# A change to a kernel

A Trainium2 kernel in raw Bass. Each change is traced through the code before it is run; then its result is given, and at the end why.

## The inputs

From the reference program:

~~~python
D_MODEL = 1024
BATCH = 1
SEQ = 512
DEPTH = 2
GRID_W = 64
CTX_LEN = 256
N_MIXERS = 2
N_LAYERS_A = (DEPTH + N_MIXERS - 1) // N_MIXERS
N_LAYERS_B = DEPTH // N_MIXERS
N_MOD = 6
NORM_EPS = 1e-6
CHUNK = 128
GMLP_WIDTH = 2 * D_MODEL
GMLP_GROUP_CH = 128
GMLP_GROUPS = GMLP_WIDTH // GMLP_GROUP_CH
LN_EPS = 1e-5
RWKV_HEAD = 64
RWKV_HEADS = D_MODEL // RWKV_HEAD
DECAY_LORA = 64
AAA_LORA = 64
GATE_LORA = 160
GN_EPS = 64e-5
N_DIR = 2
N_GROUPS = 4
EXPERTS_PER_GROUP = 8
N_EXPERTS = N_GROUPS * EXPERTS_PER_GROUP
EXPERT_HIDDEN = 512
TOP_K = 2
MOE_BLOCK = 128
HEAD_DIM = 64
BLOCK = 128
A_HEADS = 8
A_KV_HEADS = 2
A_WINDOW = 128
B_HEADS = 8
B_CONFIGS = ((128, 1), (512, 4), (2048, 16))
NUM_BUCKETS = 32
MAX_DISTANCE = 2048
C_HEADS = 16
C_Q_RANK = 256
C_KV_RANK = 128
C_NOPE = 64
C_ROPE = 32
C_V = 64
ROPE_THETA = 10000.0
EPS = 1e-6
A_WIDTH = A_HEADS * HEAD_DIM
A_KV_WIDTH = A_KV_HEADS * HEAD_DIM
B_WIDTH = B_HEADS * HEAD_DIM
AB_WIDTH = A_WIDTH + B_WIDTH
def setup_inputs(seed=0):
    out = dict(first_inputs(seed))
    for name, value in second_inputs(seed + 1).items():
        if name != "x":
            out[name + "_2"] = value
    return out
def setup_inputs(seed=0):
    import zlib
    import numpy as np
    out = dict(_drawn_inputs(seed))
    spreads = {}
    factors = {'ga_b_in': 4.689,
     'ga_ln_g': 3.171,
     'ga_ln_b': 8.0,
     'ga_b_out': 4.057,
     'rw_w1': 6.46,
     'rw_w2': 7.443,
     'rw_a1': 2.755,
     'rw_k_k': 2.849,
     'rw_ln_g': 2.81,
     'rw_ln_b': 8.0,
     'moe_b_grp': 4.407,
     'moe_b_exp': 7.235,
     'norm_w_2': 8.0,
     'ab_sinks_2': 8.0,
     'c_q_norm_2': 8.0,
     'c_kv_norm_2': 8.0,
     'final_norm_2': 2.817}
    for name, (base, spread) in spreads.items():
        noise = np.random.default_rng([zlib.crc32(name.encode()), seed]).standard_normal(out[name].shape)
        drawn = base * np.exp(spread * noise) if base else spread * noise
        out[name] = jnp.asarray(drawn.astype(out[name].dtype))
    for name, factor in factors.items():
        out[name] = (out[name] * factor).astype(out[name].dtype)
    return out
~~~

## The kernel

This version passes the check below. Parts that the changes do not touch are left out, as marked.

~~~python
from contextlib import ExitStack, contextmanager
import numpy as np
import concourse.bass as bass
from concourse import mybir
P = 128
F32 = mybir.dt.float32
I32 = mybir.dt.int32
U32 = mybir.dt.uint32
ALU = mybir.AluOpType
ACT = mybir.ActivationFunctionType
AX = mybir.AxisListType.X
D = 1024
KD = D // P
T = 512
TC = 256
NT = T // P
NTA = (T + TC) // P
# ... lines 18 to 22 left out
HALF = 512
ROWS = 32
CAP = 3 * ROWS
@contextmanager
def signals(nc, names, soft=None):
    soft = soft or {}
    with ExitStack() as held:
        sems = [soft[n] if n in soft else held.enter_context(nc.semaphore(n)) for n in names.split()]
        hard = [s for n, s in zip(names.split(), sems) if n not in soft]
        yield sems
        with nc.Block() as block:
            @block.sync
            def _(sp):
                for s in hard:
                    sp.sem_clear(s)
            if len(hard) < len(sems):
                @block.gpsimd
                def _(pool):
                    pool.dma_reset()
                    for n in names.split():
                        if n in soft:
                            pool.sem_clear(soft[n])
# ... lines 45 to 55 left out
    return bass.AP(tensor=ap.tensor, offset=ap.offset + offset, ap=[[0, parts], [1, n]])
# ... lines 57 to 65 left out
    return side_by_side({"ident": i == j, "before": i < j, "ones": np.ones((P, P)), "iota": np.tile(np.arange(P), (P, 1)),
                         "caps": np.tile(CAP + ROWS * np.arange(21), (P, 1)), "tokens": i[:, :NTA] + P * j[:, :NTA]})
def scan_constants():
    i, j = np.meshgrid(np.arange(P), np.arange(P), indexing="ij")
    at, to = np.meshgrid(np.arange(P) % CHUNK, np.arange(CHUNK), indexing="ij")
# ... lines 71 to 76 left out
    while size <= CHUNK:
        quarter = (at // size == to // size) & (at % size >= size // 2) & (to % size < size // 2)
        turned = (at // size == to // size) & (to % size >= size // 2) & (at % size < size // 2)
# ... lines 80 to 84 left out
CHUNK = 64
# ... lines 86 to 90 left out
class Core:
    def __init__(self, nc, held, ins):
        self.nc, self.ins = nc, ins
        sb = lambda name, shape, dt=F32: held.enter_context(nc.sbuf_tensor(name, shape, dt))
        self.x = sb("x_tokens", [P, NTA, D])
        self.const = sb("const_cols", [P, CONST.shape[1]])
        self.ps = held.enter_context(nc.psum_tensor("banks", [P, 8, HALF], F32))
        self.calls = 0
        self.soft = {n: held.enter_context(nc.semaphore(n)) for n in
                     "cols_in params_in pos_in x_in x_in0 x_in1 y_out y_out0 y_out1 back_in0 back_in1".split()}
        self.y_rows = nc.dram_tensor("y_rows", [E * CAP + blocks_beyond(NTA) * ROWS, D], F32, kind="Internal").ap()
        self.mods = nc.dram_tensor("mods", [2, 2, NMOD, D], F32, kind="Internal").ap()
    def c(self, name, parts=P):
        at, n = WHERE[name]
        return self.const[0:parts, at:at + n]
# ... lines 106 to 110 left out
    return bass.AP(tensor=ins["ada_b"].tensor, offset=ins["ada_b"].offset + (layer * NMOD + m0) * D + j * QW, ap=[[0, 2], [D, m1 - m0], [1, QW]])
def load_start(core, c_cols):
    nc, ins = core.nc, core.ins
    FIRST = 2
    with ExitStack() as held:
        sb = lambda name, shape, dt=F32: held.enter_context(nc.sbuf_tensor(name, shape, dt))
# ... lines 117 to 120 left out
        sems = held.enter_context(signals(nc, "c_in const_in x_loaded silu_done c_turned c_ready cleared bias_in w_in0 w_in1 product added scaled stored dve_chain"))
# ... lines 122 to 177 left out
def norm_turn(core, tiles, gains, shifts, eps, hT, keep=None, loads=None, router=None):
# ... lines 179 to 182 left out
    tag = core.calls
    srcs = list({name(row): row for row in gains + shifts if row is not None}.values())
    place = {name(row): k for k, row in enumerate(srcs)}
# ... lines 186 to 193 stand in the diff
        spread_in, squared, rooted, rstd_ready, scaled, h_ready, turned, moved_low, moved_high, chain_s, act_s = sems
        if keep is not None:
            keep, kept = keep
        with nc.Block() as block:
            @block.sync
            def _(sp):
                for k, (ap, at) in enumerate(srcs):
                    sp.dma_start(spread[:, k, :], rows(ap, at, D)).then_inc(spread_in, 16)
                if loads is not None:
                    loads(sp)
            @block.scalar
            def _(act):
                chain = Chain(act, act_s)
                for j, t in enumerate(tiles):
                    chain(act.activation(junk[:, :], core.x[:, t, :], ACT.Square, accum_out=ss[:, j:j + 1]))
                act.sem_inc(squared, 1)
                act.wait_ge(rooted, 1)
                act.activation(rs[:, :], ss[:, :], ACT.Sqrt).then_inc(rstd_ready, 1)
# ... lines 212 to 218 stand in the diff
            @block.vector
            def _(dve):
                chain = Chain(dve, chain_s)
# ... lines 222 to 224 left out
                chain(dve.reciprocal(rs[:, :], rs[:, :]))
                dve.wait_ge(spread_in, 16 * len(srcs))
                def evacuate(j):
                    dve.wait_ge(turned, 2 * j + 1)
# ... lines 229 to 243 stand in the diff
                evacuate(n - 1)
            @block.tensor
            def _(pe):
                def logits(j):
                    wr, router_in = router
                    if j == 0:
                        pe.wait_ge(router_in, 64)
# ... lines 251 to 253 left out
                    for k in range(KD):
                        pe.matmul(core.ps[:, LOGITS, t * ROUTER:(t + 1) * ROUTER], hT[:, k, t * P:(t + 1) * P], wr[:, k, :], start=k == 0, stop=k == KD - 1)
                for j in range(n):
                    pe.wait_ge(h_ready, j + 1)
                    if j >= 2:
                        pe.wait_ge(moved_low, j - 1)
                        pe.wait_ge(moved_high, j - 1)
# ... lines 261 to 267 stand in the diff
                if router is not None:
                    logits(n - 1)
def mod_row(core, layer, stream, m):
    return (core.mods, ((layer * 2 + stream) * NMOD + m) * D)
def gmlp(core, hT, c_cols):
# ... lines 273 to 279 left out
    with ExitStack() as held:
        sb = lambda name, shape, dt=F32: held.enter_context(nc.sbuf_tensor(name, shape, dt))
# ... lines 282 to 295 left out
        REST = [(0, m) for m in range(2, NMOD)] + [(1, m) for m in range(NMOD)]
        WS_BANKS = (6, 7, 0, 1)
        SLOTS, UNIT, BEGIN = 4, 2, 2
# ... lines 299 to 306 left out
        sems = held.enter_context(signals(nc, "consts_in ln_g_in ln_b_in cols_in w0_in w1_in v_sum v_biased v_done u_sum u_done ws_turned ws_ready dve_chain varied rooted zeros_set y_cleared mod_cleared mod_bias_in ada_in0 ada_in1 ada_in2 ada_in3 ada_used mod_added mod_scaled mod_stored", core.soft))
# ... lines 308 to 314 left out
        with nc.Block() as block:
            @block.sync
            def _(sp):
# ... lines 318 to 323 left out
                def load_ada(u):
                    layer, m = REST[u // (KD // UNIT)]
# ... lines 326 to 342 left out
                for layer, m0, n0, n1 in ((0, 2, 0, NMOD - 2), (1, 0, NMOD - 2, len(REST))):
                    for j in range(STRIPS):
                        sp.dma_start(core.mods[layer][:, m0:NMOD, j * QW:(j + 1) * QW], mod[strip_rows(j), n0:n1, :]).then_inc(mod_stored, 16)
# ... lines 346 to 351 left out
            def _(pool):
# ... lines 353 to 356 left out
                beyond = core.y_rows[E * CAP:, :].rearrange("r (q c) -> (r q) c", c=HALF // 2).rearrange("(n p) c -> p n c", p=P)
                pool.dma_start(beyond, zeros[:, :].unsqueeze(1).to_broadcast([P, beyond.shape[1], HALF // 2])).then_inc(y_cleared, 16)
                pool.wait_ge(y_cleared, 16)
            @block.tensor
            def _(pe):
# ... lines 362 to 385 left out
                for g in range(KW):
                    pe.transpose(core.ps[:, WS_BANKS[g // 4], (g % 4) * P:(g % 4 + 1) * P], ws[:, g, :], core.c("ident")).then_inc(ws_turned, 1)
# ... lines 388 to 478 left out
        sems = held.enter_context(signals(nc, "mixed multiplied wo_in0 wo_in1 out_sum added rows_in dve_chain2"))
# ... lines 480 to 536 left out
                        last.then_inc(out_sum, 1)
E = 32
EG = 8
NG = 4
# ... lines 541 to 546 stand in the diff
    tl = nt * P
    nb = E + blocks_beyond(nt) + 1
    with ExitStack() as held:
# ... lines 550 to 556 stand in the diff
        home = sb("row_of_choice", [P, 2, nt], U32)
        beyond = sb("blocks_beyond", [P, blocks_beyond(nt) + 2], I32)
        xb = sb("x_rows_beyond", [ROWS, D])
        gate_src = ins["moe_w_gate"][layer].rearrange("e (k p) f -> e p k f", p=P)
        up_src = ins["moe_w_up"][layer].rearrange("e (k p) f -> e p k f", p=P)
# ... lines 562 to 570 stand in the diff
                sp.dma_start(wr[:, :, NG:], ins["moe_w_exp"][layer].rearrange("(k p) n -> p k n", p=P)).then_inc(router_in, 16)
# ... lines 572 to 588 stand in the diff
    with ExitStack() as held:
        sb = lambda name, shape, dt=F32: held.enter_context(nc.sbuf_tensor(f"{name}_{layer}", shape, dt))
        logits = sb("router_logits", [P, nt, ROUTER])
# ... lines 592 to 609 left out
        s = held.enter_context(signals(nc, "dve_chain shifted exp_done second exp2_done chosen placed spread tabled"))
        chain_s, shifted, exp_done, second, exp2_done, chosen, placed, spread, tabled = s
        iota, caps, tokens = core.c("iota"), core.c("caps"), core.c("tokens")
        per = lambda ap, n: ap.unsqueeze(2).to_broadcast([P, nt, n])
        over = lambda ap, n: ap.unsqueeze(1).to_broadcast([P, nt, n])
        flat = lambda ap: ap.rearrange("p a t -> p (a t)")
# ... lines 616 to 623 stand in the diff
                sums = core.ps[:, 1, 0:(nt + 1) * E].rearrange("p (t e) -> p t e", e=E)
                pe.matmul(core.ps[:, 1, 0:(nt + 1) * E], core.c("before"), both[:, :, :].rearrange("p t e -> p (t e)"), start=True, stop=False)
                for u in range(nt):
                    last = pe.matmul(sums[:, u + 1:, :], core.c("ones"), both[:, u, :].unsqueeze(1).to_broadcast([P, nt - u, E]), start=False, stop=u == nt - 1)
                last.then_inc(placed, 1)
                pe.wait_ge(spread, 1)
                for n in range(2 * nt):
                    last = pe.matmul(core.ps[0:CAP, 2, 0:nb], lane_hot[:, n, :], token_at[:, n, :], start=n == 0, stop=n == 2 * nt - 1)
# ... lines 632 to 639 left out
            def _(dve):
# ... lines 641 to 679 left out
                where, moved, blk, first, got, row = (slot[:, n, :] for n in range(6))
# ... lines 681 to 698 left out
                last.then_inc(spread, 1)
                dve.tensor_tensor(owner[:, :, :], whole.unsqueeze(1).to_broadcast([P, nbb + 1, E]), iota[:, 0:nbb + 1].unsqueeze(2).to_broadcast([P, nbb + 1, E]), ALU.is_le)
                dve.scalar_tensor_tensor(back[:, :], got, float(-E), first, ALU.add, ALU.mult)
                dve.tensor_copy(beyond[:, 0:1], whole[:, E - 1:E])
                do(dve.scalar_tensor_tensor(row, got, float(CAP), row, ALU.mult, ALU.add))
                dve.tensor_reduce(owners[:, :], owner[:, :, :], AX, ALU.add)
                do(dve.scalar_tensor_tensor(row, back[:, :], float(ROWS - CAP), row, ALU.mult, ALU.add))
                dve.tensor_copy(flat(home[:, :, :]), row)
# ... lines 707 to 713 stand in the diff
    GROUPS, QUARTERS = CAP // ROWS, P // ROWS
    FQ, DQ = F // QUARTERS, D // QUARTERS
    y_blocks = y_rows[0:E * CAP, :].rearrange("(b g l) (q c) -> b q l g c", g=GROUPS, l=ROWS, q=QUARTERS)
    with ExitStack() as held:
        sb = lambda name, shape, dt=F32: held.enter_context(nc.sbuf_tensor(f"{name}_{layer}", shape, dt))
# ... lines 719 to 722 left out
        hT = sb("hidden_turned", [P, GROUPS, P])
        ys = sb("y_out_rows", [P, 2, GROUPS, DQ])
        s = held.enter_context(signals(nc, "x_in0 x_in1 x_turned x_low x_high gu_sum silu_done h_ready h_turned hT_ready y_sum y_low y_high y_out0 y_out1 x_in", core.soft))
        x_in0, x_in1, x_turned, x_low, x_high, gu_sum, silu_done, h_ready, h_turned, hT_ready, y_sum, y_low, y_high, y_out0, y_out1, x_beyond = s
        x_in, y_out = [x_in0, x_in1], [y_out0, y_out1]
        strip = lambda j: slice(ROWS * j, ROWS * (j + 1))
        with nc.Block() as block:
            @block.sync
# ... lines 731 to 745 stand in the diff
            def _(pool):
                def gather(e):
                    pool.indirect_dma_start(xs[:, e % 2, :], None, h_rows, bass.IndirectOffsetOnAxis(ap=index[0:CAP, e:e + 1].bitcast(U32), axis=0)).then_inc(x_in[e % 2], 16)
                gather(0)
                gather(1)
                for e in range(E):
# ... lines 752 to 759 left out
                    if e + 2 == E:
                        pool.indirect_dma_start(xb[:, :], None, h_rows, bass.IndirectOffsetOnAxis(ap=index[0:ROWS, E:E + 1].bitcast(U32), axis=0)).then_inc(x_beyond, 16)
# ... lines 762 to 765 left out
            def _(pe):
                def turn_x(e):
# ... lines 768 to 771 left out
                    for k in range(KD):
                        last = pe.transpose(ps[:, X_LOW + k // 4, (k % 4) * CAP:(k % 4 + 1) * CAP], xs[:, e % 2, k * P:(k + 1) * P], core.c("ident", CAP)[:, 0:CAP])
                    last.then_inc(x_turned, 1)
                def gate_up(e, g):
                    if e:
                        pe.wait_ge(h_ready, GROUPS * (e - 1) + g + 1)
# ... lines 778 to 784 stand in the diff
                    if e or g:
                        pe.wait_ge(hT_ready, GROUPS * e + g)
                    pe.transpose(ps[:, H, g * P:(g + 1) * P], h[:, g, :], core.c("ident")).then_inc(h_turned, 1)
                def down(e, g):
                    pe.wait_ge(hT_ready, GROUPS * e + g + 1)
# ... lines 790 to 793 left out
                    for k in range(KF):
                        for j in range(QUARTERS):
                            last = pe.matmul(ps[strip(j), Y + g // 2, (g % 2) * DQ:(g % 2 + 1) * DQ], hT[:, g, strip(k)], wd[:, e % 2, k, j * DQ:(j + 1) * DQ],
                                             start=k == 0, stop=k == KF - 1)
                    if g:
                        last.then_inc(y_sum, 1)
                turn_x(0)
                for e in range(E):
# ... lines 802 to 809 stand in the diff
                    gate_up(e, 2)
                    turn_h(e, 1)
                    if e + 1 < E:
                        turn_x(e + 1)
                    turn_h(e, 2)
                    pe.wait_ge(down_in[r], 16 * (e // 2 + 1))
                    for g in range(GROUPS):
                        down(e, g)
            @block.scalar
            def _(act):
                def move_x(e):
                    act.wait_ge(x_turned, e + 1)
                    if e >= 2:
                        act.wait_ge(gu_sum, GROUPS * (e - 1))
                    act.activation(xT[:, e % 2, 4:8, :].rearrange("p k c -> p (k c)"), ps[:, X_HIGH, 0:4 * CAP], ACT.Copy).then_inc(x_high, 1)
                move_x(0)
                for e in range(E):
                    for g in range(GROUPS):
                        act.wait_ge(gu_sum, GROUPS * e + g + 1)
                        if e:
                            act.wait_ge(h_ready, GROUPS * (e - 1) + g + 1)
                        act.activation(sg[:, g, :], ps[:, GU + g, 0:FQ], ACT.Silu).then_inc(silu_done, 1)
# ... lines 832 to 838 left out
            def _(dve):
                def move_x(e):
                    dve.wait_ge(x_turned, e + 1)
                    if e >= 2:
                        dve.wait_ge(gu_sum, GROUPS * (e - 1))
                    dve.tensor_copy(xT[:, e % 2, 0:4, :].rearrange("p k c -> p (k c)"), ps[:, X_LOW, 0:4 * CAP]).then_inc(x_low, 1)
                def hidden(e, g):
                    dve.wait_ge(silu_done, GROUPS * e + g + 1)
                    if e:
                        dve.wait_ge(h_turned, GROUPS * (e - 1) + g + 1)
                    dve.tensor_tensor(h[:, g, :], sg[:, g, :], ps[:, GU + g, FQ:2 * FQ], ALU.mult).then_inc(h_ready, 1)
                def move_h(e, g):
                    dve.wait_ge(h_turned, GROUPS * e + g + 1)
# ... lines 852 to 868 left out
def experts_beyond(core, layer, nt, h_rows, y_rows, index, beyond, xb, next_gu, next_d, wgu, wd, gate_src, up_src, down_src):
    nc, ps = core.nc, core.ps
    X, GU, H, Y = 0, 1, 2, 3
    QUARTERS = P // ROWS
    FQ, DQ = F // QUARTERS, D // QUARTERS
    strip = lambda j: slice(ROWS * j, ROWS * (j + 1))
    y_blocks = y_rows[E * CAP:, :].rearrange("(b l) (q c) -> q l b c", l=ROWS, q=QUARTERS)
    with ExitStack() as held:
        sb = lambda name, shape, dt=F32: held.enter_context(nc.sbuf_tensor(f"{name}_b{layer}", shape, dt))
# ... lines 878 to 881 left out
        hT = sb("hidden_turned", [P, P])
        ys = sb("y_out_rows", [P, DQ])
        left = nc.values_load(beyond[0:1, 0:1], min_val=0, max_val=blocks_beyond(nt))
        def block_beyond(b):
            with signals(nc, "lanes_set x_in gu_here d_here x_turned x_moved gu_sum silu_done h_ready h_turned hT_ready y_sum y_ready y_stored", core.soft) as (
                    lanes_set, x_in, gu_here, d_here, x_turned, x_moved, gu_sum, silu_done, h_ready, h_turned, hT_ready, y_sum, y_ready, y_stored):
                with nc.Block() as block:
                    @block.sync
                    def _(sp):
                        e = sp.value_load(beyond[0:1, bass.ds(b + 2, 1)], min_val=0, max_val=E - 1)
                        sp.wait_ge(next_gu, 32)
                        sp.sem_clear(next_gu)
                        sp.sem_inc(gu_here, 1)
                        sp.wait_ge(next_d, 16)
# ... lines 896 to 903 stand in the diff
                    def _(pool):
                        pool.tensor_copy(lanes[:, :], index[0:ROWS, bass.ds(b + E + 1, 1)]).then_inc(lanes_set, 1)
                        pool.wait_ge(lanes_set, 1)
                        pool.wait_ge(x_turned, 1)
                        pool.indirect_dma_start(xb[:, :], None, h_rows, bass.IndirectOffsetOnAxis(ap=lanes[:, 0:1].bitcast(U32), axis=0)).then_inc(x_in, 16)
                        pool.wait_ge(x_in, 16)
                    @block.tensor
                    def _(pe):
                        for k in range(KD):
                            last = pe.transpose(ps[:, X, k * ROWS:(k + 1) * ROWS], xb[:, k * P:(k + 1) * P], core.c("ident", ROWS)[:, 0:ROWS])
                        last.then_inc(x_turned, 1)
                        pe.wait_ge(x_moved, 1)
                        pe.wait_ge(gu_here, 1)
# ... lines 917 to 923 stand in the diff
                        pe.wait_ge(hT_ready, 1)
                        pe.wait_ge(d_here, 1)
                        for k in range(KF):
                            for j in range(QUARTERS):
                                last = pe.matmul(ps[strip(j), Y, 0:DQ], hT[:, strip(k)], wd[:, 0, k, j * DQ:(j + 1) * DQ], start=k == 0, stop=k == KF - 1)
                        last.then_inc(y_sum, 1)
                    @block.scalar
                    def _(act):
                        act.wait_ge(gu_sum, 1)
                        act.activation(sg[:, :], ps[:, GU, 0:FQ], ACT.Silu).then_inc(silu_done, 1)
                        act.wait_ge(y_ready, 1)
                        for j in range(QUARTERS):
                            act.dma_start(y_blocks[j][:, bass.ds(b, 1), :], ys[strip(j), :].unsqueeze(1)).then_inc(y_stored, 16)
                        act.wait_ge(y_stored, 16 * QUARTERS)
                    @block.vector
                    def _(dve):
# ... lines 940 to 942 left out
                        dve.tensor_tensor(h[:, :], sg[:, :], ps[:, GU, FQ:2 * FQ], ALU.mult).then_inc(h_ready, 1)
# ... lines 944 to 950 left out
def combine(core, layer, nt, y_rows, weights, home, next_gu, next_d):
    nc = core.nc
    with ExitStack() as held:
        sb = lambda name, shape, dt=F32: held.enter_context(nc.sbuf_tensor(f"{name}_{layer}", shape, dt))
# ... lines 955 to 959 left out
        with nc.Block() as block:
            @block.sync
            def _(sp):
# ... lines 963 to 965 left out
                sp.wait_ge(next_gu, 32)
                sp.wait_ge(next_d, 16)
            @block.gpsimd
            def _(pool):
                for t in range(nt):
                    if t >= 2:
                        pool.wait_ge(y_added, t - 1)
                    for c in range(2):
                        pool.indirect_dma_start(y[:, t % 2, c, :], None, y_rows, bass.IndirectOffsetOnAxis(ap=home[:, c, t:t + 1], axis=0)).then_inc(y_in[t % 2], 16)
# ... lines 975 to 990 left out
CHUNKS = TA // CHUNK
# ... lines 992 to 1014 left out
        sb = lambda name, shape, dt=F32: held.enter_context(nc.sbuf_tensor(name, shape, dt))
# ... lines 1016 to 1033 left out
    ps = core.ps
    HT2 = TA // 2
    with ExitStack() as held:
        sb = lambda name, shape, dt=F32: held.enter_context(nc.sbuf_tensor(name, shape, dt))
# ... lines 1038 to 1050 left out
        for kind, first in (("r", 2), ("k", 4)):
# ... lines 1052 to 1162 left out
        sb = lambda name, shape, dt=F32: held.enter_context(nc.sbuf_tensor(name, shape, dt))
# ... lines 1164 to 1168 left out
            "E": sb(f"exp_whole{q}", [P, DIRS, CHUNKS]),
        } for q in range(2)]
        outs = [{
            "F": sb(f"state_factor{q}", [P, DIRS, CHUNKS, CHUNK]), "G": sb(f"state_addend{q}", [P, DIRS, CHUNKS, CHUNK]),
# ... lines 1173 to 1197 left out
class Prepare:
# ... lines 1199 to 1201 left out
        self.core, self.c_, self.params, self.tw, self.ta, self.bonus = core, c_, params, tw, ta, bonus
        self.r_dram, self.k_dram, self.v_dram = r_dram, k_dram, v_dram
        sb = lambda name, shape: held.enter_context(core.nc.sbuf_tensor(name, shape, F32))
# ... lines 1205 to 1215 left out
        self.c, self.to = c, to
    def use(self, sems):
        self.s = dict(zip(self.SIGNALS.split(), sems))
    def alone(self):
        with signals(self.core.nc, self.SIGNALS) as sems:
# ... lines 1221 to 1237 left out
    def load(self, sp):
        s, ins, c = self.s, self.core.ins, self.c
        sp.dma_start(self.k, self.k_dram[bass.ds(c, 1)].rearrange("a p t -> p (a t)")).then_inc(s["k_in"], 16)
        sp.dma_start(self.w2[:, :], ins["rw_w2"][0].rearrange("z r d -> (z r) d")[:, bass.ds(c * P, P)]).then_inc(s["lora_in"], 16)
        sp.dma_start(self.a2[:, :], ins["rw_a2"][0].rearrange("z r d -> (z r) d")[:, bass.ds(c * P, P)]).then_inc(s["lora_in"], 16)
        sp.dma_start(self.r, self.r_dram[bass.ds(c, 1)].rearrange("a p t -> p (a t)")).then_inc(s["r_in"], 16)
        sp.dma_start(self.to["V"][:, :, :], self.v_dram.rearrange("(t p) d -> p t d", p=P)[:, :, bass.ds(c * P, P)]).then_inc(s["v_in"], 16)
        sp.wait_ge(s["v_in"], 16)
    def on_tensor(self, pe):
        s, ps, H2 = self.s, self.core.ps, TA // 2
# ... lines 1248 to 1273 left out
        s, ps, H2, pc = self.s, self.core.ps, TA // 2, self.pc
# ... lines 1275 to 1277 left out
        act.activation(self.kk, self.k, ACT.Copy, scale=col("k_k"))
# ... lines 1279 to 1310 left out
    def on_vector(self, dve):
        s, ps, H2, b, pc = self.s, self.core.ps, TA // 2, self.to, self.pc
        r, kk, kk2, km = self.r, self.kk, self.kk2, [self.km0, self.km1]
        by_chunk = lambda ap: ap.rearrange("p (c t) -> p c t", t=CHUNK)
        spread = lambda ap: ap.unsqueeze(2).to_broadcast([P, CHUNKS, CHUNK])
# ... lines 1316 to 1339 left out
        for half in range(2):
# ... lines 1341 to 1393 left out
class Scan:
# ... lines 1395 to 1400 left out
        self.core, self.c, self.b, self.S, self.y_tokens, self.y_dram = core, c, b, S, y_tokens, y_dram
    def use(self, sems):
        self.s = dict(zip(self.SIGNALS.split(), sems))
    def alone(self):
        with signals(self.core.nc, self.SIGNALS) as sems:
# ... lines 1406 to 1419 left out
    def store(self, sp):
        sp.wait_ge(self.s["y_moved"], 1)
        sp.dma_start(self.y_dram.rearrange("(t p) d -> p t d", p=P)[:, :, bass.ds(self.c * P, P)], self.y_tokens[:, :, :]).then_inc(self.s["y_stored"], 16)
        sp.wait_ge(self.s["y_stored"], 16)
    def on_tensor(self, pe):
        s, ps, b, S, NC, row = self.s, self.core.ps, self.b, self.S, self.NC, self.ROW
# ... lines 1426 to 1451 left out
        s, ps, b, S, NC = self.s, self.core.ps, self.b, self.S, self.NC
# ... lines 1453 to 1458 left out
                    dve.scalar_tensor_tensor(S[:, z, (j + 1) % 2, :], ps[:, 3, z * CHUNK:(z + 1) * CHUNK], b["E"][:, z, ch:ch + 1], b["G"][:, z, ch, :],
                                             ALU.mult, ALU.add).then_inc(s["state"], 1)
# ... lines 1461 to 1481 left out
def chunks(core, c_, b, scratch, scan, prepare):
    nc, ps = core.nc, core.ps
    PAIRS = [(4, 5), (0, 1), (2, 3)]
    out = b["kept"]
    with ExitStack() as held:
# ... lines 1487 to 1491 left out
        DVE = Turns(["LR_0", "LR_1", "XA_0", "XA_1", "MR_0", "MR_1"] + [f"XX{n}_{h}" for n in lv for h in range(2)] + ["QG", "F"])
# ... lines 1493 to 1511 left out
        with nc.Block() as block:
# ... lines 1513 to 1648 left out
                dve.tensor_copy(out["E"][:, :, :], b["E"][:, :, :])
# ... lines 1650 to 1689 left out
                        last = dve.tensor_tensor(out["F"][:, :, at, :], by_dir(fours(ps[:, 4 * cc + 2, 0:4 * CHUNK])),
                                                 c_("ident64").unsqueeze(1).unsqueeze(1).to_broadcast([P, DIRS, 2, CHUNK]), ALU.add)
# ... lines 1692 to 1737 left out
            def _(pool):
# ... lines 1739 to 1741 left out
                ident = c_("ident64").unsqueeze(1).to_broadcast([P, 8, CHUNK])
# ... lines 1743 to 1763 left out
def rwkv_out(core, layer, tg, tg2, bonus, v_dram, y_dram, x_parked):
    nc, ins, ps = core.nc, core.ins, core.ps
    HEADS = 2 * KD
    with ExitStack() as held:
        sb = lambda name, shape, dt=F32: held.enter_context(nc.sbuf_tensor(name, shape, dt))
# ... lines 1769 to 1771 left out
        spread = sb("head_gain_bias", [P, 3, D])
# ... lines 1773 to 1777 left out
        wo_in, small_in, y_in0, y_in1, gate_sum, centred, squares, var_ready, root_ready, y_ready, y_turned, yt_low, yt_high, out_sum, x_added, chain_s, x_in_again = s
# ... lines 1779 to 1781 left out
        with nc.Block() as block:
# ... lines 1783 to 1798 left out
            def _(pe):
# ... lines 1800 to 1807 left out
                for t in range(NT):
                    pe.wait_ge(y_ready, t + 1)
                    for half in range(2):
                        for k in range(4):
                            c0 = (half * 4 + k) * P
# ... lines 1813 to 1880 left out
C_Q, C_KV, ROPE = 256, 128, 32
QK = HD + ROPE
C_FIRST = C_Q + C_KV + ROPE
# ... lines 1884 to 1904 left out
def norm_in_place(core, gain, dst=None):
    nc = core.nc
    with ExitStack() as held:
        tag = "last" if dst is not None else "mid"
        sb = lambda name, shape, dt=F32: held.enter_context(nc.sbuf_tensor(f"{name}_{tag}", shape, dt))
        g = sb("gain_spread", [P, D])
        junk = sb("squares", [P, D])
# ... lines 1912 to 1943 left out
    nc, ps = core.nc, core.ps
    n = len(units)
    with ExitStack() as held:
        sb = lambda name, shape, dt=F32: held.enter_context(nc.sbuf_tensor(f"{name}_{tag}", shape, dt))
# ... lines 1948 to 2020 left out
def gated_out(core, tag, o, z, w, w_in):
    nc, ps = core.nc, core.ps
    with ExitStack() as held:
        sb = lambda name, shape, dt=F32: held.enter_context(nc.sbuf_tensor(f"{name}_{tag}", shape, dt))
        oT = sb("o_turned", [P, 2, KD, P])
        s = held.enter_context(signals(nc, "gated turned low high out_sum added"))
        gated, turned, low, high, out_sum, added = s
        with nc.Block() as block:
            @block.tensor
            def _(pe):
                def turn(t):
                    pe.wait_ge(gated, t + 1)
                    for half in range(2):
                        for k in range(4):
                            c0 = (half * 4 + k) * P
# ... lines 2036 to 2079 left out
def window_layer(core):
    nc, ins, ps = core.nc, core.ins, core.ps
    with ExitStack() as held:
        sb = lambda name, shape, dt=F32: held.enter_context(nc.sbuf_tensor(name, shape, dt))
# ... lines 2084 to 2094 left out
        for h in range(A_HEADS + B_HEADS):
            for t in range(NT):
                row = slice(64 * (h % 2), 64 * (h % 2) + 64)
                a = h < A_HEADS
                first = max(t - 1, 0) if a else 0
# ... lines 2100 to 2111 left out
    nc, ins, ps = core.nc, core.ins, core.ps
    with ExitStack() as held:
        sb = lambda name, shape, dt=F32: held.enter_context(nc.sbuf_tensor(name, shape, dt))
# ... lines 2115 to 2208 left out
    nc, ins, ps = core.nc, core.ins, core.ps
    with ExitStack() as held:
        sb = lambda name, shape, dt=F32: held.enter_context(nc.sbuf_tensor(name, shape, dt))
# ... lines 2212 to 2228 left out
def latent_inputs(core, hT, qT, kT, v, z, con):
    nc, ins, ps = core.nc, core.ins, core.ps
    HF = ROPE // 2
    with ExitStack() as held:
        sb = lambda name, shape, dt=F32: held.enter_context(nc.sbuf_tensor(name, shape, dt))
# ... lines 2234 to 2241 left out
        first = sb("c_first", [P, NT, C_FIRST])
        junk = sb("c_squares", [P, C_Q])
# ... lines 2244 to 2432 left out
        core = Core(nc, held, ins)
# ... lines 2434 to 2466 left out
~~~

## The check

Each version is built for the chip and then run in the instruction-level simulator with its race detector on. The run must end, and the outputs must be finite and agree with the reference within bounds. A version can fail by a data race, a semaphore race, a deadlock, NaN or inf, wrong values, a read of memory that it has not written, or a refusal by the build. The simulator fills memory that was never written with NaN and refuses most reads of bytes that still belong to an earlier tile. The race detector takes semaphore waits and drains, with what follows from them, as order. Queue order serves between TensorE's matmuls and transposes, except in the row-tile case below; on another engine it does not order a compute instruction's write after an earlier compute instruction's read, whatever the distance. It also counts as data races, when nothing orders them, two engines on one PSUM bank and 32-partition quadrant, reads included; two matmuls from different row tiles of one tiling mode into one bank and quadrant; and two Pool instructions in which different Q7 cores both read or both write the same 16 partitions, the cores being counted from each operand's start partition. A wait on an engine's compute instruction covers its earlier compute instructions. Most reads of SBUF or PSUM bytes last written under another tensor's name are refused, padding included.

## Change 1, to the kernel above

~~~diff
--- before.py
+++ after.py
@@ -186,8 +186,9 @@
     with ExitStack() as held:
         sb = lambda name, shape, dt=F32: held.enter_context(nc.sbuf_tensor(f"{name}_{tag}", shape, dt))
         spread = sb("spread_rows", [P, len(srcs), D])
-        h = sb("h_tokens", [P, 2, D])
-        junk = sb("squares", [P, D])
+        deep = 2 if keep is None else KEPT
+        h = sb("h_tokens", [P, deep, D])
+        junk = sb("squares", [P, D]) if keep is None else h[:, deep - 1, :]
         ss = sb("sum_squares", [P, n])
         rs = sb("rstd", [P, n])
         sems = held.enter_context(signals(nc, "spread_in squared rooted rstd_ready scaled h_ready turned moved_low moved_high dve_chain act_chain"))
@@ -212,7 +213,7 @@
                 for j, t in enumerate(tiles):
                     if keep is not None:
                         act.wait_ge(h_ready, j + 1)
-                        act.dma_start(keep[t * P:(t + 1) * P, :], h[:, j % 2, :]).then_inc(kept[j % 2], 16)
+                        act.dma_start(keep[t * P:(t + 1) * P, :], h[:, j % deep, :]).then_inc(kept[j % deep], 16)
                     act.wait_ge(turned, 2 * j + 2)
                     act.activation(hT[:, 4:8, t * P:(t + 1) * P], core.ps[:, 2 * (j % 2) + 1, :].rearrange("p (k c) -> p k c", k=4),
                                    ACT.Copy).then_inc(moved_high, 1)
@@ -229,15 +230,15 @@
                     dve.tensor_copy(hT[:, 0:4, tiles[j] * P:(tiles[j] + 1) * P],
                                     core.ps[:, 2 * (j % 2), :].rearrange("p (k c) -> p k c", k=4)).then_inc(moved_low, 1)
                 for j, t in enumerate(tiles):
-                    if j >= 2:
-                        dve.wait_ge(turned, 2 * (j - 1))
+                    if j >= deep:
+                        dve.wait_ge(turned, 2 * (j - deep + 1))
                         if keep is not None:
-                            dve.wait_ge(kept[j % 2], 16 * (j // 2))
+                            dve.wait_ge(kept[j % deep], 16 * (j // deep))
                     g, s = place[name(gains[j])], shifts[j]
-                    op = dve.scalar_tensor_tensor(h[:, j % 2, :], core.x[:, t, :], rs[:, j:j + 1], spread[:, g, :], ALU.mult, ALU.mult)
+                    op = dve.scalar_tensor_tensor(h[:, j % deep, :], core.x[:, t, :], rs[:, j:j + 1], spread[:, g, :], ALU.mult, ALU.mult)
                     if s is not None:
                         chain(op)
-                        op = dve.tensor_tensor(h[:, j % 2, :], h[:, j % 2, :], spread[:, place[name(s)], :], ALU.add)
+                        op = dve.tensor_tensor(h[:, j % deep, :], h[:, j % deep, :], spread[:, place[name(s)], :], ALU.add)
                     op.then_inc(h_ready, 1)
                     if j >= 1:
                         evacuate(j - 1)
@@ -261,7 +262,7 @@
                     for half in range(2):
                         for k in range(4):
                             c0 = (half * 4 + k) * P
-                            last = pe.transpose(core.ps[:, 2 * (j % 2) + half, k * P:(k + 1) * P], h[:, j % 2, c0:c0 + P], core.c("ident"))
+                            last = pe.transpose(core.ps[:, 2 * (j % 2) + half, k * P:(k + 1) * P], h[:, j % deep, c0:c0 + P], core.c("ident"))
                         last.then_inc(turned, 1)
                     if router is not None and j:
                         logits(j - 1)
@@ -541,6 +542,8 @@
 F = 512
 KF = F // P
 ROUTER = NG + E
+KEPT = 5
+SPARE = E % 3
 LOGITS = 4
 def moe(core, layer, nt):
     nc, ins = core.nc, core.ins
@@ -550,7 +553,7 @@
         sb = lambda name, shape, dt=F32: held.enter_context(nc.sbuf_tensor(f"{name}_{layer}", shape, dt))
         h_rows = nc.dram_tensor(f"h_rows_{layer}", [tl, D], F32, kind="Internal").ap()
         y_rows = core.y_rows
-        wgu = sb("w_gate_up_ring", [P, 2, 2, KD, F])
+        wgu = [sb(f"w_gate_up{r}", [P, 2, KD, F]) for r in range(2)]
         wd = sb("w_down_ring", [P, 2, KF, D])
         weights = sb("choice_weights", [P, 2, nt])
         index = sb("cell_index", [CAP, nb], I32)
@@ -562,9 +565,9 @@
         down_src = ins["moe_w_down"][layer].rearrange("e (k p) d -> e p k d", p=P)
         wr = sb("router_w", [P, KD, ROUTER])
         br = sb("router_b", [P, ROUTER])
-        gate_in, gate_in1, up_in, up_in1, down_in, down_in1, router_in, kept0, kept1, next_gu, next_d = held.enter_context(
-            signals(nc, "gate_in0 gate_in1 up_in0 up_in1 down_in0 down_in1 router_in kept0 kept1 next_gu next_d"))
-        gate_in, up_in, down_in = [gate_in, gate_in1], [up_in, up_in1], [down_in, down_in1]
+        gu_in0, gu_in1, gu_in2, down_in, down_in1, router_in, kept0, kept1, kept2, kept3, kept4, next_gu, next_d = held.enter_context(
+            signals(nc, "gu_in0 gu_in1 gu_in2 down_in0 down_in1 router_in kept0 kept1 kept2 kept3 kept4 next_gu next_d"))
+        gu_in, down_in, kept = [gu_in0, gu_in1, gu_in2], [down_in, down_in1], [kept0, kept1, kept2, kept3, kept4]
         def loads(sp):
             with nc.allow_non_contiguous_dma(reason="router weights: rows of 4 and 32 columns"):
                 sp.dma_start(wr[:, :, 0:NG], ins["moe_w_grp"][layer].rearrange("(k p) n -> p k n", p=P)).then_inc(router_in, 16)
@@ -572,17 +575,21 @@
                 sp.dma_start(br[:, 0:NG], rows(ins["moe_b_grp"], layer * NG, NG)).then_inc(router_in, 16)
                 sp.dma_start(br[:, NG:], rows(ins["moe_b_exp"], layer * E, E)).then_inc(router_in, 16)
             for r in range(2):
-                sp.dma_start(wgu[:, r, 0, :, :], gate_src[r]).then_inc(gate_in[r], 16)
-                sp.dma_start(wgu[:, r, 1, :, :], up_src[r]).then_inc(up_in[r], 16)
+                sp.dma_start(wgu[r][:, 0, :, :], gate_src[r]).then_inc(gu_in[r], 16)
+                sp.dma_start(wgu[r][:, 1, :, :], up_src[r]).then_inc(gu_in[r], 16)
                 sp.dma_start(wd[:, r, :, :], down_src[r]).then_inc(down_in[r], 16)
+        def load_third(sp):
+            sp.dma_start(wgu[2][:, 0, :, :], gate_src[2]).then_inc(gu_in[2], 16)
+            sp.dma_start(wgu[2][:, 1, :, :], up_src[2]).then_inc(gu_in[2], 16)
         with nc.sbuf_tensor(f"h_turned_{layer}", [P, KD, tl], F32) as hT:
             norm_turn(core, list(range(nt)), [mod_row(core, layer, t >= NT, 4) for t in range(nt)],
-                      [mod_row(core, layer, t >= NT, 3) for t in range(nt)], 1e-6, hT, keep=(h_rows, [kept0, kept1]), loads=loads, router=(wr, router_in))
-        route(core, layer, nt, nb, br, [kept0, kept1], weights, index, home, beyond)
-        experts(core, layer, h_rows, y_rows, index, wgu, wd, gate_src, up_src, down_src, gate_in, up_in, down_in, beyond, xb, next_gu, next_d)
+                      [mod_row(core, layer, t >= NT, 3) for t in range(nt)], 1e-6, hT, keep=(h_rows, kept), loads=loads, router=(wr, router_in))
+        wgu.append(sb("w_gate_up2", [P, 2, KD, F]))
+        route(core, layer, nt, nb, br, kept, weights, index, home, beyond, load_third)
+        experts(core, layer, h_rows, y_rows, index, wgu, wd, gate_src, up_src, down_src, gu_in, down_in, beyond, xb, next_gu, next_d)
         experts_beyond(core, layer, nt, h_rows, y_rows, index, beyond, xb, next_gu, next_d, wgu, wd, gate_src, up_src, down_src)
         combine(core, layer, nt, y_rows, weights, home, next_gu, next_d)
-def route(core, layer, nt, nb, br, kept, weights, index, home, beyond):
+def route(core, layer, nt, nb, br, kept, weights, index, home, beyond, load_third):
     nc = core.nc
     nbb = blocks_beyond(nt)
     more = nbb // 2
@@ -616,8 +623,9 @@
         with nc.Block() as block:
             @block.sync
             def _(sp):
-                sp.wait_ge(kept[0], 16 * ((nt + 1) // 2))
-                sp.wait_ge(kept[1], 16 * (nt // 2))
+                load_third(sp)
+                for r in range(min(nt, KEPT)):
+                    sp.wait_ge(kept[r], 16 * len(range(r, nt, KEPT)))
             @block.tensor
             def _(pe):
                 pe.wait_ge(chosen, 1)
@@ -707,7 +715,7 @@
                 dve.tensor_scalar(beyond[:, 1:nbb + 2], owners[:, :], float(E - 1), None, ALU.min)
                 dve.wait_ge(tabled, 1)
                 dve.tensor_copy(index[:, :], core.ps[0:CAP, 2, 0:nb])
-def experts(core, layer, h_rows, y_rows, index, wgu, wd, gate_src, up_src, down_src, gate_in, up_in, down_in, beyond, xb, next_gu, next_d):
+def experts(core, layer, h_rows, y_rows, index, wgu, wd, gate_src, up_src, down_src, gu_in, down_in, beyond, xb, next_gu, next_d):
     nc = core.nc
     ps = core.ps
     X_LOW, X_HIGH, GU, H, Y = 0, 1, 2, 5, 6
@@ -731,15 +739,16 @@
             def _(sp):
                 for e in range(2, E):
                     r = e % 2
-                    sp.wait_ge(gu_sum, GROUPS * (e - 1))
-                    sp.dma_start(wgu[:, r, 0, :, :], gate_src[e]).then_inc(gate_in[r], 16)
-                    sp.dma_start(wgu[:, r, 1, :, :], up_src[e]).then_inc(up_in[r], 16)
+                    if e > 2:
+                        sp.wait_ge(gu_sum, GROUPS * (e - 2))
+                        sp.dma_start(wgu[e % 3][:, 0, :, :], gate_src[e]).then_inc(gu_in[e % 3], 16)
+                        sp.dma_start(wgu[e % 3][:, 1, :, :], up_src[e]).then_inc(gu_in[e % 3], 16)
                     sp.wait_ge(y_sum, 2 * (e - 1))
                     sp.dma_start(wd[:, r, :, :], down_src[e]).then_inc(down_in[r], 16)
                 first = sp.value_load(beyond[0:1, 1:2], min_val=0, max_val=E - 1)
-                sp.wait_ge(gu_sum, GROUPS * (E - 1))
-                sp.dma_start(wgu[:, 0, 0, :, :], gate_src[bass.ds(first, 1)].rearrange("a p k f -> p (a k) f")).then_inc(next_gu, 16)
-                sp.dma_start(wgu[:, 0, 1, :, :], up_src[bass.ds(first, 1)].rearrange("a p k f -> p (a k) f")).then_inc(next_gu, 16)
+                sp.wait_ge(gu_sum, GROUPS * (E - 2))
+                sp.dma_start(wgu[SPARE][:, 0, :, :], gate_src[bass.ds(first, 1)].rearrange("a p k f -> p (a k) f")).then_inc(next_gu, 16)
+                sp.dma_start(wgu[SPARE][:, 1, :, :], up_src[bass.ds(first, 1)].rearrange("a p k f -> p (a k) f")).then_inc(next_gu, 16)
                 sp.wait_ge(y_sum, 2 * (E - 1))
                 sp.dma_start(wd[:, 0, :, :], down_src[bass.ds(first, 1)].rearrange("a p k f -> p (a k) f")).then_inc(next_d, 16)
             @block.gpsimd
@@ -778,7 +787,7 @@
                     for k in range(KD):
                         for j in range(QUARTERS):
                             last = pe.matmul(ps[strip(j), GU + g, 0:2 * FQ].rearrange("p (a c) -> p a c", a=2), xT[:, e % 2, k, strip(g)],
-                                             wgu[:, e % 2, :, k, j * FQ:(j + 1) * FQ], start=k == 0, stop=k == KD - 1)
+                                             wgu[e % 3][:, :, k, j * FQ:(j + 1) * FQ], start=k == 0, stop=k == KD - 1)
                     last.then_inc(gu_sum, 1)
                 def turn_h(e, g):
                     pe.wait_ge(h_ready, GROUPS * e + g + 1)
@@ -802,8 +811,7 @@
                     r = e % 2
                     pe.wait_ge(x_low, e + 1)
                     pe.wait_ge(x_high, e + 1)
-                    pe.wait_ge(gate_in[r], 16 * (e // 2 + 1))
-                    pe.wait_ge(up_in[r], 16 * (e // 2 + 1))
+                    pe.wait_ge(gu_in[e % 3], 32 * (e // 3 + 1))
                     gate_up(e, 0)
                     gate_up(e, 1)
                     turn_h(e, 0)
@@ -896,8 +904,8 @@
                         sp.sem_clear(next_d)
                         sp.sem_inc(d_here, 1)
                         sp.wait_ge(gu_sum, 1)
-                        sp.dma_start(wgu[:, 0, 0, :, :], gate_src[bass.ds(e, 1)].rearrange("a p k f -> p (a k) f")).then_inc(next_gu, 16)
-                        sp.dma_start(wgu[:, 0, 1, :, :], up_src[bass.ds(e, 1)].rearrange("a p k f -> p (a k) f")).then_inc(next_gu, 16)
+                        sp.dma_start(wgu[SPARE][:, 0, :, :], gate_src[bass.ds(e, 1)].rearrange("a p k f -> p (a k) f")).then_inc(next_gu, 16)
+                        sp.dma_start(wgu[SPARE][:, 1, :, :], up_src[bass.ds(e, 1)].rearrange("a p k f -> p (a k) f")).then_inc(next_gu, 16)
                         sp.wait_ge(y_sum, 1)
                         sp.dma_start(wd[:, 0, :, :], down_src[bass.ds(e, 1)].rearrange("a p k f -> p (a k) f")).then_inc(next_d, 16)
                     @block.gpsimd
@@ -917,7 +925,7 @@
                         for k in range(KD):
                             for j in range(QUARTERS):
                                 last = pe.matmul(ps[strip(j), GU, 0:2 * FQ].rearrange("p (a c) -> p a c", a=2), xT[:, k, :],
-                                                 wgu[:, 0, :, k, j * FQ:(j + 1) * FQ], start=k == 0, stop=k == KD - 1)
+                                                 wgu[SPARE][:, :, k, j * FQ:(j + 1) * FQ], start=k == 0, stop=k == KD - 1)
                         last.then_inc(gu_sum, 1)
                         pe.wait_ge(h_ready, 1)
                         pe.transpose(ps[:, H, 0:P], h[:, :], core.c("ident")).then_inc(h_turned, 1)
~~~

### Trace

1. Hunks in order.
   - norm_turn buffers: h becomes `[P, deep, D]`, with deep = 5 when keep is given. junk becomes `h[:, 4, :]`.
   - ACT store: slot and semaphore use `j % deep`.
   - DVE: the guard starts at `j >= deep`.
   - PE transpose: slot `j % deep`.
   - Constants: KEPT = 5, SPARE = 32 % 3 = 2.
   - moe: wgu becomes two 32 KiB tensors. The semaphores become gu_in0..2 and kept0..4. load_third is added. `w_gate_up2` is allocated after h_turned closes, and route receives load_third.
   - route SP: `load_third(sp)` stands first, then the kept waits.
   - experts: ring of three on `e % 3`, with thresholds `GROUPS * (e - 2)` and `32 * (e // 3 + 1)`.
   - experts_beyond: uses wgu[SPARE].

2. Could junk in slot 4 collide with h? ACT writes it in the Square loop, each in `chain(...)`, before `act.sem_inc(squared, 1)`. The Sqrt comes after `act.wait_ge(rooted, 1)` and increments rstd_ready. DVE needs rs from that Sqrt before its first h write, and a wait on an engine's compute instruction covers its earlier compute instructions. The DVE line with that wait is left out, but the value read from rs requires it in any version. At j = 4, DVE writes slot 4 after all of this. The DVE accumulator dependency on ss follows the same path as junk. Closed.

3. The h ring with nt = 6: j = 0..4 write slots 0..4 without a guard. j = 5 waits `turned >= 2*(5-5+1) = 2`, so tile 0's transposes are done, and `kept[0] >= 16`, so the first store is done. Then slot 0 is rewritten and ACT stores it again, taking kept[0] to 32. With keep None, deep = 2 gives `2*(j-1)`, as before. With nt = 4 no guard is ever reached, and all four stores may still be in flight when norm_turn returns.

4. Who waits for those stores? ACT's loop ends with the moved_high activation, and the printed numbers (212 to 218, then `@block.vector` at 219) leave no room for a wait on kept. The waits stand in route: `sp.wait_ge(kept[r], 16 * len(range(r, nt, KEPT)))`. For nt = 6 the counts are 32, 16, 16, 16, 16; for nt = 4 they are 16 four times. The counts are right. Their position is the question: `load_third(sp)` now precedes them.

5. Where does wgu[2] lie? Its size is 2*8*512*4 = 32768 bytes per partition. It is allocated once h_turned and everything above it are freed, so under scoped stack placement it starts at h_turned's base B.
   - nt = 6: h_turned is 8*768*4 = 24576. spread holds four rows, 16384. h spans B+40960 to B+61440. wgu[2] ends at B+32768, covering h_turned and half of spread, and misses h.
   - nt = 4: h_turned is 16384. spread holds two rows (every t < NT), 8192. h spans B+24576 to B+45056. wgu[2] covers B+24576..B+32768, which is slots 0 and 1 exactly.

   The calls of moe are left out. The nt parameter, the name `min(nt, KEPT)` and rwkv_out's `for t in range(NT)` indicate that the second layer uses nt = 4.

6. With nt = 4, is the third-weight DMA ordered after the stores? ACT issues `act.dma_start(keep[...], h[:, 0, :]).then_inc(kept[0], 16)` and later slot 1's. SP issues `dma_start(wgu[2][:, 0, :, :], ...)` at route's start, before any wait on kept. The end of a Block orders engines, but an issued DMA runs on the DMA engines. The Trainium skill's DMA page says that nothing orders two DMAs but the completion semaphore, whatever queue they use. So a DMA read of slots 0 and 1 and a DMA write of the same bytes are unordered. Within wgu[2], offset 24576..32768 lies in the up half, so it is the second DMA of load_third that hits them.

7. Does the nt = 6 layer escape? route's own tensors now sit above wgu[2], from B+32768, with 8192 bytes before h slot 0. Visible sizes: logits 6*36*4 = 864. lane_hot has at least 12 rows of 96, 4608. token_at is 12 by nb, with nb above 33, at least 1600. The two-dimensional owner is (nbb+1)*32*4, over 2 KiB if nbb is near 19. both is at least 768. With the unseen softmax buffers this passes 8192. So a route tensor reaches h slot 0, whose second store (j = 5) only SP awaits, and next come slots 1 to 4. Were they awaited by DVE? Only SP's kept waits are visible. Any unseen use of kept[0], kept[1] would have had to change with the new counts, and no such line is in the diff. DVE writes there overlap the ACT store's read. Before the change, route's small tensors began at B, 40960 bytes below h (24576 for nt = 4), so they were clear of it.

8. A correction to the weight of step 7: exact route placement rests on left-out lines, so its overlap is likely rather than proven. For nt = 4 route's tensors begin at B+32768, which is slot 2's first byte, so even the first tensor there overlays slot 2, whose store is unawaited by DVE. That needs no size sum.

9. The expert ring: experts 0 and 1 are loaded early and 2 by load_third. e = 3 waits `gu_sum >= 3`, so expert 0's three groups are done, and it refills wgu[0]. e = 16 waits 42, experts 0..13 done, and refills wgu[1], last used by 13. e = 31 waits 87, expert 28 done, refilling wgu[1]. SPARE = 2 was last used by 29, and the wait of `3*30 = 90` covers it.

10. PE waits: e = 0 and 2 need 32; e = 3 needs 64 on gu_in[0]; e = 31 needs 32*11 = 352 on gu_in[1], from 1, 4, ..., 31, eleven pairs. Both DMAs of a pair share a semaphore, but only the full sum is awaited, and the next pair starts after the previous was consumed. Unambiguous.

11. experts_beyond reads wgu[SPARE], filled under next_gu by the same two-DMA pattern, with refills after gu_sum. Its tensor stays alive because `sb` enters the outer held. The matmul slice `[:, :, k, ...]` keeps [P, 2, FQ], legal as before.

12. Space: x 24576, wgu 98304, wd 32768, xb 4096 and expert buffers near 25 KiB stay around 185 KiB. norm_turn's peak with nt = 6 is near 190 KiB plus constants. Both look under about 208 KiB, with no tight sum.

13. Weighing: the ring counts, junk alias and spare slot hold. The fault is memory reuse. The h_tokens stores are still unawaited when load_third's DMA (nt = 4) and route's DVE writes (probably both layers) land on the same bytes. The order is absent on every schedule, whatever values result, so the detector is expected to report a data race first. The remaining doubt is the allocator's placement and unseen route lines.

Verdict before the run: it fails with a data race (chance of passing: 12 in 100).

### Result

The version failed with a data race.

~~~text
RaceCondition: Single-core race (core 0)
WRITE(choice_0) without proper synchronization with prior op READ(h_tokens_2) that updates kept1 to 16, but this WRITE only waited on kept1 >= 0. The prior op is SDMA packets on HWDGE queue of Activation (qActDynamicHW) engines 0,1,2,3,4,5,6,7,8,9,10,11,12,13,14,15 (#29 on engine 0).
Prior Instruction I-2324 : ACT DMACopy wait:S[h_ready]>=2 out=[dt.float32@h_rows_0_set+131072:[[1024, 128], [1, 1024]]] in=[dt.float32@h_tokens_2_set+1024:[[5120, 128], [1, 1024]]] queue=qActDynamicHW mode=Copy oob_is_err=True cce_op=AluOpType.bypass single_packet=False ant_dge_precooked=True  update:S[kept1]+=16
Current Instruction I-2617 : DVE TensorReduce wait:S[dve_chain]>=11 out=[dt.float32@choice_0_set:[[12, 128], [1, 6]]] in=[dt.float32@hit_0_set:[[192, 128], [32, 6], [1, 32]]] op=AluOpType.min axis=AxisListType.X  update:S[dve_chain]++1
~~~

## Trying a fix

Trace steps 7 and 8 found this fault: the write of `choice_0` meets tile 1's store, which still reads slot 1 of `h_tokens_2` (`kept1` to 16). A repair must await every store before norm_turn's buffers are freed; waits there protect `load_third` and both layers.

~~~diff
--- before.py
+++ after.py
@@ -203,4 +203,7 @@
                 if loads is not None:
                     loads(sp)
+                if keep is not None:
+                    for r in range(min(n, KEPT)):
+                        sp.wait_ge(kept[r], 16 * len(range(r, n, KEPT)))
             @block.scalar
             def _(act):
~~~

SP now reaches the end of norm_turn's Block only after the full counts, 32 and four times 16 for six tiles or four times 16 for four. Later writes on the freed bytes then follow the stores. SP has issued all its loads before these waits, so no circle arises, and no space is added. The waits in route become redundant but harmless. The remaining risk is a second fault in the weight ring or in left-out lines. Chance of passing: 88 in 100.

The patched version passed the check.

The pass bears the cause out for the simulator; the patched version was not run on a chip. The patch cures the fault, since each store lands before its bytes are reused. It gives up the overlap of the last stores with `load_third` and `route`. "A repair must await every store before norm_turn's buffers are freed" is too strict: before their reuse is enough. The kept waits in `route` are now redundant and could go.

## Why change 1 failed

A DMA's read of its source holds those bytes until the read is known complete, as awaiting its full completion count shows, and an engine that writes them next must be ordered after that. So must a DMA, unless each of its packets follows, in the same ring, the packets that read the bytes it writes. The Trainium skill's DMA page gives the rule that only the full count shows a DMA done. The original kernel also left its final waits to SP in `route`; what protected it was likely placement alone. A chip has the same missing order and could store overwritten tokens in `h_rows`; not run.

The trace in hindsight. The forecast before the first run was right. Steps 7 and 8 decided it: a tensor of `route` reaches an h slot whose store only SP awaits. Step 13 names `load_third`'s DMA at nt = 4 beside the DVE writes; the reported pair is layer 0's DVE write. The nt = 4 DMA overlap of step 6 was not reported; in the patched version the waits in norm_turn come before `load_third`. Step 6 put its rule too broadly: within one ring a later packet's write does come after an earlier packet's read. Its conclusion stands, since the stores are issued by ACT and `load_third` by SP, on different queues. Steps 2, 5, 7 and 8 rested partly on left-out lines or assumed placement; the message settles that route's tensors reach h slot 1 and that the DVE write had no wait on that slot's semaphore.

To carry over. When a buffer is added between scopes or a ring is deepened, list the DMAs still reading the freed buffers. Check that each is awaited before its bytes are reused, not by one engine in a later Block where others already write.
